# A change to a kernel

A Trainium2 kernel in raw Bass. Each change is traced through the code before it is run; then its result is given, and at the end why.

## The inputs

From the reference program:

~~~python
D_MODEL = 1024
BATCH = 1
SEQ = 512
DEPTH = 1
MEM_LEN = 256
EPS = 1e-6
M_HEADS = 4
M_INNER = 2 * D_MODEL
M_HD = M_INNER // M_HEADS
M_CONV = 4
M_CHUNK = 128
A_HEADS = 8
A_QK = D_MODEL // 16
A_V = 2 * A_QK
A_WIDTH = A_HEADS * A_V
Q_BLOCK = 128
X_HEADS = 4
X_HD = D_MODEL // X_HEADS
X_WIDTH = X_HEADS * X_HD
REL_BUCKETS = 32
REL_MAX_DIST = 128
D_FF = 2816
N_BRANCH = 3
IN_SIZES = [M_INNER, M_INNER, M_HEADS, M_HEADS,
            A_HEADS * 2 * A_QK, A_HEADS * 2 * A_QK, A_WIDTH,
            X_WIDTH, N_BRANCH * D_MODEL]
IN_WIDTH = sum(IN_SIZES)
IN_SPLITS = [int(s) for s in np.cumsum(IN_SIZES)[:-1]]
kernel_name = 'hybrid_mlstm_diffattn_xattn_block'
~~~

The reference program's inputs, by name, type and shape:

~~~text
x: float32 [1, 512, 1024]
mem: float32 [1, 256, 1024]
positions: int32 [512]
rel_bias: float32 [32, 8]
ffn1_norm: float32 [1, 1024]
ffn1_w_gu: float32 [1, 1024, 5632]
ffn1_w_down: float32 [1, 2816, 1024]
mix_norm: float32 [1, 1024]
mem_norm: float32 [1, 1024]
w_in: float32 [1, 1024, 11272]
b_if: float32 [1, 8]
b_gate: float32 [1, 3072]
m_conv_w: float32 [1, 4, 2048]
m_conv_b: float32 [1, 2048]
m_wq: float32 [1, 4, 512, 512]
m_wk: float32 [1, 4, 512, 512]
m_wv: float32 [1, 4, 512, 512]
m_head_norm: float32 [1, 2048]
a_lam_q1: float32 [1, 64]
a_lam_k1: float32 [1, 64]
a_lam_q2: float32 [1, 64]
a_lam_k2: float32 [1, 64]
a_head_norm: float32 [1, 1024]
w_mem_kv: float32 [1, 1024, 2048]
w_branch_m: float32 [1, 2048, 1024]
w_branch_a: float32 [1, 1024, 1024]
w_branch_x: float32 [1, 1024, 1024]
w_out: float32 [1, 1024, 1024]
ffn2_norm: float32 [1, 1024]
ffn2_w_gu: float32 [1, 1024, 5632]
ffn2_w_down: float32 [1, 2816, 1024]
final_norm: float32 [1024]
~~~

## The kernel

This version passes the check below. Parts that the changes do not touch are left out, as marked.

~~~python
from contextlib import ExitStack
import numpy as np
import concourse.bass as bass
from concourse import mybir
F32 = mybir.dt.float32
F32R = mybir.dt.float32r
BF16 = mybir.dt.bfloat16
I32 = mybir.dt.int32
ALU = mybir.AluOpType
ACT = mybir.ActivationFunctionType
AX = mybir.AxisListType
P = 128
S = 512
D = 1024
KD = D // P
NT = S // P
F = 2816
KF = F // P
COLS = 256
EPS = 1e-6
KB = 1024
MEM = 256
MT = MEM // P
M_HEADS = 4
M_HD = 2 * D // M_HEADS
MK = M_HD // P
CHUNKS = S // P
A_HEADS = 8
A_QK = 64
X_HEADS = 4
X_HD = D // X_HEADS
BUCKETS = 32
LAM_INIT = 0.2
A_SCALE = A_QK ** -0.5
X_SCALE = X_HD ** -0.5
# ... lines 36 to 39 left out
C_XM, C_O, C_IF = 0, 2 * D, 4 * D
C_QA = C_IF + 2 * M_HEADS
C_KA, C_VA, C_QX, C_G = C_QA + D, C_QA + 2 * D, C_QA + 3 * D, C_QA + 4 * D
WIDE = 512
# ... lines 44 to 47 left out
        self.reader = [None] * 8
def build(nc, t):
    ctx = ExitStack()
    with ctx:
        def sem(name):
            return ctx.enter_context(nc.semaphore(name))
        base = -(-nc.sbuf_base // 64) * 64
        def at(name, kb, shape, dtype=F32):
            return nc.alloc_sbuf_tensor_at(name, shape, dtype, offset=base + int(kb * KB))
# ... lines 57 to 60 left out
        h_hi = at("h_hi", 64, [P, KD, S], F32R)
        h_lo = at("h_lo", 80, [P, KD, S], F32R)
        merged = at("merged", 96, [P, KD, S])
        ident = at("ident", 112, [P, P])
        ones = at("ones", 112.5, [P, P])
        par = at("par", 113, [P, 176])
        eps_c = at("eps_c", 114, [P, 1])
        smalls = at("smalls", 114.0625, [P, 40])
        mask = at("mask", 114.25, [P, P])
        Z = 115
# ... lines 71 to 107 left out
        g_neg = at("g_neg", Z + 87.5, [M_HEADS, S])
        tokp = at("tokp", Z + 89.5, [P, 4, CHUNKS, M_HEADS])
        m_small = at("m_small", Z + 89.75, [P, 64])
        sel = at("sel", Z + 90.25, [M_HEADS, M_HEADS, P])
        decay = m_small[:, 0:8]
# ... lines 113 to 115 left out
        xm_hi = at("xm_hi", Z + 8.5, [P, MK, S], F32R)
        xm_lo = at("xm_lo", Z + 16.5, [P, MK, S], F32R)
        xc_hi = at("xc_hi", Z + 24.5, [P, MK, S], F32R)
        xc_lo = at("xc_lo", Z + 32.5, [P, MK, S], F32R)
        q_f = at("q_f", Z + 40.5, [P, MK, S])
        k_f = at("k_f", Z + 48.5, [P, MK, S])
# ... lines 122 to 128 stand in the diff
        s_w = at("s_w", Z + 82.5, [P, CHUNKS, P])
        y_f = [at(f"y_f{i}", Z + 80.5 + 2 * i, [P, S]) for i in range(2)]
# ... lines 131 to 137 stand in the diff
        q_a = [at(f"q_a{i}", Z + 16 + 8 * i, [P, 2, S]) for i in range(2)]
        k_a = [at(f"k_a{i}", Z + 20 + 8 * i, [P, 2, S]) for i in range(2)]
        ya_hi = at("ya_hi", Z + 32, [P, KD, S], F32R)
        ya_lo = at("ya_lo", Z + 48, [P, KD, S], F32R)
        bias_sb = [at(f"bias_sb{i}", Z + 64 + 2 * i, [P, S]) for i in range(4)]
        probs = [at(f"probs{i}", Z + 72 + 4 * i, [P, 2, S]) for i in range(2)]
# ... lines 144 to 149 stand in the diff
        memn_lo = at("memn_lo", Z + 8, [P, KD, MEM], F32R)
# ... lines 151 to 156 left out
        yx_hi = at("yx_hi", Z + 48, [P, KD, S], F32R)
        yx_lo = at("yx_lo", Z + 64, [P, KD, S], F32R)
# ... lines 159 to 164 left out
        pair = [ctx.enter_context(nc.psum_tensor(f"pair{i}", [P, 2, S], F32)) for i in range(4)]
        PC = {}
        col = 0
# ... lines 168 to 172 left out
        def pcol(name, k):
            return par[:, PC[name][0] + k:PC[name][0] + k + 1]
# ... lines 175 to 177 left out
        block_done = sem("block_done")
# ... lines 179 to 206 left out
        g_ready = sem("g_ready")
# ... lines 208 to 214 left out
        k_made = sem("k_made")
        v_made = sem("v_made")
        o_made = sem("o_made")
        negm_spread = sem("negm_spread")
        w_arg = sem("w_arg")
# ... lines 220 to 224 left out
        num_ready = sem("num_ready")
        upd_ready = sem("upd_ready")
        c_made = sem("c_made")
        r_made = sem("r_made")
        h_part = sem("h_part")
        h_made = sem("h_made")
# ... lines 231 to 235 left out
        bm_added = sem("bm_added")
        g_sig_made = sem("g_sig_made")
        mg_made = sem("mg_made")
# ... lines 239 to 249 left out
        a_tr_made = sem("a_tr_made")
# ... lines 251 to 253 left out
        a_r = sem("a_r")
        a_y = sem("a_y")
        a_yh = sem("a_yh")
        a_yl = sem("a_yl")
# ... lines 258 to 275 left out
        x_yl = sem("x_yl")
# ... lines 277 to 297 left out
        n_mix = NormSems("n_mix")
# ... lines 299 to 315 stand in the diff
        def _(sp):
# ... lines 317 to 322 left out
            def load_next(src, kts=8, width=COLS):
                load(q.block, q.block % 2, src, kts, width)
                q.block += 1
            def ffn_loads(w_gu, w_down):
# ... lines 327 to 336 left out
                for m in range(4):
                    for k0 in (0, 8, 16):
# ... lines 339 to 353 stand in the diff
                load_next(narrow(t["w_in"], 0, KD, C_XM + h * M_HD + m * COLS))
            xm_load(0, 0)
# ... lines 356 to 371 stand in the diff
            for hp in range(4):
                load_next(narrow(t["w_in"], 0, KD, C_QA + hp * COLS))
# ... lines 374 to 433 left out
        def _(act):
# ... lines 435 to 500 left out
            def next_hi():
                if q.block + 2 < TOTAL:
                    hi_at(q.block + 2, 0)
                q.block += 1
            def done(k=0):
                act.wait_ge(block_done, q.block + 1 + k)
            chain = [0]
            def link(ins):
                chain[0] += 1
                ins.then_inc(chain_a, 1)
                act.wait_ge(chain_a, chain[0])
# ... lines 512 to 533 left out
            def head_act(h):
# ... lines 535 to 537 left out
# ... lines 538 to 562 stand in the diff
                    nc.scalar.activation(h_m[:, c, :], pair[2 + c % 2][:, 1, :], ACT.Copy,
                                         scale=den[:, 8 * (c % 2) + 4:8 * (c % 2) + 5]).then_inc(h_part, 1)
                    if c > 0:
                        act.wait_ge(h_made, 3 * h + c)
# ... lines 567 to 571 left out
                for c in range(CHUNKS):
                    nc.scalar.activation(h_m[:, c, :], h_m[:, c, :], ACT.Copy, scale=sumsq[:, c:c + 1])\
# ... lines 574 to 604 stand in the diff
                        next_hi()
                    next_hi()
                    if m < 3:
                        gate_sigmoid(gate, base, m + 1)
                    if split:
                        act.wait_ge(mg_made, base + m + 1)
                        nc.scalar.activation(mg_hi[:, 2 * m:2 * m + 2, :], merged[:, 2 * m:2 * m + 2, :], ACT.Copy)\
                            .then_inc(mgh_made, 1)
            def attention_act():
# ... lines 614 to 626 left out
                def exps(u):
                    b = u % 2
                    for j in range(2):
                        act.wait_ge(a_shifted, 2 * u + j + 1)
                        nc.scalar.activation(probs[b][:, j, :], probs[b][:, j, :], ACT.Exp,
                                             bias=smalls[:, 8 + 2 * b + j:9 + 2 * b + j], scale=A_SCALE,
                                             accum_out=smalls[:, 12 + 2 * b + j:13 + 2 * b + j]).then_inc(a_exp, 1)
# ... lines 634 to 644 stand in the diff
                    act.wait_ge(a_y, e + 1)
                    nc.scalar.activation(ya_hi[:, e, :], y_af[:, :], ACT.Copy).then_inc(a_yh, 1)
# ... lines 647 to 744 left out
            ffn_act(ffn[0], n_mix, bias=True)
            norm_hi(n_mix)
# ... lines 747 to 753 stand in the diff
            cross_act()
            merge_act(2, 8, split=True)
# ... lines 756 to 764 left out
        def _(dve):
# ... lines 766 to 833 left out
            def next_lo():
                if q.block + 2 < TOTAL:
                    lo_at(q.block + 2, 0)
                q.block += 1
            def done(k=0):
                dve.wait_ge(block_done, q.block + 1 + k)
            chain = [0]
            def link(ins):
                chain[0] += 1
                ins.then_inc(chain_d, 1)
                dve.wait_ge(chain_d, chain[0])
# ... lines 845 to 880 left out
            def gates_dve():
# ... lines 882 to 904 left out
                for c in range(2):
                    ins = v.tensor_scalar(dec_diag[:, c, :], ident[0:M_HEADS, 0:M_HEADS], dec_row[:, c:c + 1], None,
                                          ALU.mult)
                ins.then_inc(g_diag, 1)
# ... lines 909 to 923 stand in the diff
                    dve.wait_ge(chain_d, chain[0])
                for e in range(MK):
# ... lines 926 to 934 left out
                else:
                    chain[0] += 1
                    ins.then_inc(chain_d, 1)
# ... lines 938 to 963 stand in the diff
                dve.wait_ge(w_made, h + 1)
# ... lines 965 to 994 stand in the diff
                        link(v.scalar_tensor_tensor(out=d[:, 0:1], in0=small[:, 5:6],
                                                    scalar=tokp[:, 1, c, h:h + 1], in1=d[:, 1:2],
# ... lines 997 to 1000 left out
                    if c > 0:
                        dve.wait_ge(r_made, g + 1)
                        link(v.tensor_tensor(d[:, 5:6], d[:, 4:5], tokp[:, 1, c, h:h + 1], ALU.mult))
                        dve.wait_ge(h_part, g + 1)
# ... lines 1005 to 1011 stand in the diff
                        dve.wait_ge(yml_made, MK * h + e - 1)
                    v.scalar_tensor_tensor(out=y_f[e % 2][:, :], in0=pair[2 + e // 2][:, e % 2, :],
                                           scalar=pcol("m_head_norm", MK * h + e), in1=o_sig[:, e, :],
                                           op0=ALU.mult, op1=ALU.mult).then_inc(yf_made, 1)
# ... lines 1016 to 1023 stand in the diff
                    done()
                    for j in range(2):
                        ms = merged[:, 4 * m + 2 * j:4 * m + 2 * j + 2, :]
# ... lines 1027 to 1034 left out
            def y_lo(h, e):
# ... lines 1036 to 1050 stand in the diff
                    dve.wait_ge(g_sig_made, base + m + 1)
                    link(v.tensor_tensor(g_tmp[:, :, :], g_sig[:, :, :], pair[2 * (m % 2) + 1][:, :, :], ALU.mult))
                    v.tensor_tensor(ms, ms, g_tmp[:, :, :], ALU.add).then_inc(mg_made, 1)
                    next_lo()
                    if split:
                        dve.wait_ge(mgh_made, m + 1)
                        v.tensor_tensor(mg_lo[:, 2 * m:2 * m + 2, :], ms,
                                        mg_hi[:, 2 * m:2 * m + 2, :].bitcast(F32), ALU.subtract).then_inc(mgl_made, 1)
            def attention_dve():
# ... lines 1060 to 1071 left out
                def shifts(u):
# ... lines 1073 to 1077 left out
                    for j in range(2):
# ... lines 1079 to 1081 left out
                        v.tensor_scalar(smalls[:, 8 + 2 * b + j:9 + 2 * b + j], top, -A_SCALE, None, ALU.mult)\
# ... lines 1083 to 1091 stand in the diff
                    v.tensor_tensor(ya_lo[:, e, :], y_af[:, :], ya_hi[:, e, :].bitcast(F32), ALU.subtract)\
                        .then_inc(a_yl, 1)
                shifts(0)
                for u in range(4 * A_HEADS):
# ... lines 1096 to 1103 left out
                    v.scalar_tensor_tensor(out=probs[b][:, 0, :], in0=probs[b][:, 1, :], scalar=r[:, 1:2],
                                           in1=probs[b][:, 0, :], op0=ALU.mult, op1=ALU.add).then_inc(a_mixed, 1)
                    if u % 4 == 1 and e >= 0:
# ... lines 1107 to 1117 stand in the diff
                        dve.wait_ge(mem_turned, k // 4 + 1)
                    v.tensor_scalar(memn_f[:, k, :], pair[2 + k // 4][:, k // 2 % 2, k % 2 * MEM:(k % 2 + 1) * MEM],
                                    pcol("mem_norm", k), None, ALU.mult).then_inc(memn_made, 1)
# ... lines 1121 to 1165 left out
            norm_split(n_mix, "mix_norm")
# ... lines 1167 to 1177 stand in the diff
            dve.wait_ge(n_fin.r_made, 1)
# ... lines 1179 to 1184 left out
        def _(pe):
# ... lines 1186 to 1268 left out
            def claim(bank):
                if q.reader[bank]:
                    pe.wait_ge(*q.reader[bank])
            def claim_pair(k, sem_, value):
                claim(2 * k)
                claim(2 * k + 1)
                q.reader[2 * k] = q.reader[2 * k + 1] = (sem_, value)
            def next_narrow(k, xs_hi, xs_lo, reader, cols=None, ready=None):
                claim_pair(k, *reader)
                pe.wait_ge(lo_made, q.block + 1)
                out = pair[k] if cols is None else pair[k][:, :, 0:cols]
                narrow_block(q.block % 2, out, xs_hi, xs_lo, 0, KD, True, True, ready)
                q.block += 1
# ... lines 1282 to 1287 left out
            def wide_features(k, xs_hi, xs_lo):
                wh, wl = wide_slot()
                for m in range(4):
                    for kt in range(4):
                        mm = product(pair[k + m // 2][:, m % 2, :], wh[:, kt, m * P:(m + 1) * P],
                                     wl[:, kt, m * P:(m + 1) * P], xs_hi[:, kt, :], xs_lo[:, kt, :],
                                     kt == 0, kt == 3)
                mm.then_inc(block_done, 1)
            def wide_tokens(k, xs_hi, xs_lo, x0, tiles, first, last):
                wh, wl = wide_slot()
                for a in range(tiles):
                    out = pair[k + a // 2][:, a % 2, :]
                    for kt in range(4):
                        xh = xs_hi[:, x0 + kt, a * P:(a + 1) * P]
                        nc.tensor.matmul(out, xh, wh[:, kt, :], start=first and kt == 0, stop=False)
                        nc.tensor.matmul(out, xh, wl[:, kt, :], start=False, stop=False)
                        mm = nc.tensor.matmul(out, xs_lo[:, x0 + kt, a * P:(a + 1) * P], wh[:, kt, :],
                                              start=False, stop=last and kt == 3)
                mm.then_inc(block_done, 1)
            def gates_pe():
# ... lines 1308 to 1312 left out
                for j in range(2):
                    c0 = j * M_HEADS
                    for k in range(KD):
                        if j == 0:
                            pe.wait_ge(n_mix.ready, k + 1)
                        mm = product(pair[0][:, j, :], wh[:, k, c0:c0 + P], wl[:, k, c0:c0 + P],
                                     h_hi[:, k, :], h_lo[:, k, :], k == 0, k == KD - 1)
# ... lines 1320 to 1376 stand in the diff
                    if c < CHUNKS - 1:
# ... lines 1378 to 1393 left out
                                                  start=True, stop=True)
# ... lines 1395 to 1424 stand in the diff
                        mm = nc.tensor.transpose(pair[2 + e // 2][:, e % 2, c * P:(c + 1) * P],
                                                 h_m[:, c, e * P:(e + 1) * P], ident[:, :])
# ... lines 1427 to 1432 stand in the diff
                    for k in range(2):
                        claim_pair(2 * m + k, bm_added, 4 * h + 2 * m + k + 1)
                    wide_features(2 * m, ym_hi, ym_lo)
            def filler(reader):
# ... lines 1437 to 1440 left out
                for piece in range(4):
# ... lines 1442 to 1448 left out
                    if piece == 3:
# ... lines 1450 to 1462 stand in the diff
                    if m == 0:
                        pe.wait_ge(*ready)
                    next_narrow(2 * (m % 2) + 1, xs_hi, xs_lo, (mg_made, base + m + 1))
            def attention_pe():
# ... lines 1467 to 1479 left out
                def scores(u):
                    hh, qt, hb = (u // 4) % 2, u % 4, (u // 8) % 2
                    b = u % 2
                    if u < 2:
                        claim(4 + 2 * b)
                        claim(5 + 2 * b)
                    else:
                        pe.wait_ge(a_shifted, 2 * (u - 2) + 2)
                    if u % 8 == 0:
                        pe.wait_ge(qa_made, u // 8 + 1)
                        pe.wait_ge(ka_made, u // 8 + 1)
                    for j in range(2):
                        r = slice(j * A_QK, (j + 1) * A_QK)
                        mm = nc.tensor.matmul(pair[2 + b][:, j, :], q_a[hb][r, hh, qt * P:(qt + 1) * P],
                                              k_a[hb][r, hh, :], start=True, stop=True)
                    mm.then_inc(a_scored, 1)
                next_narrow(0, h_hi, h_lo, (qa_made, 1))
                next_narrow(1, h_hi, h_lo, (ka_made, 1))
# ... lines 1498 to 1533 stand in the diff
                                                 probs[u % 2][:, 0, k * P:(k + 1) * P], ident[:, :])
# ... lines 1535 to 1537 left out
                for k in range(KD):
                    for a in range(MT):
                        col = (k % 2) * MEM + a * P
                        mm = nc.tensor.transpose(pair[2 + k // 4][:, k // 2 % 2, col:col + P],
                                                 mem_tok[:, a, k * P:(k + 1) * P], ident[:, :])
# ... lines 1543 to 1550 stand in the diff
# ... lines 1551 to 1558 left out
                def scores(u):
                    h, qt = u // 4, u % 4
                    if u < 2:
                        claim(4 + u)
                        claim(6 + u)
                    else:
                        pe.wait_ge(x_exp, u - 1)
                    if qt == 0:
                        pe.wait_ge(qx_made, h + 1)
                    for k in range(2):
                        mm = nc.tensor.matmul(pair[2][:, u % 2, 0:MEM], q_x[:, 2 * h + k, qt * P:(qt + 1) * P],
                                              k_x[:, 2 * h + k, :], start=k == 0, stop=k == 1)
                    mm.then_inc(x_scored, 1)
                def head_out(h):
                    pe.wait_ge(x_tr_made, 4 * h + 4)
                    claim_pair(X_OUT_PAIR[h], x_yl, h + 1)
                    for j in range(2):
                        for a in range(MT):
                            mm = nc.tensor.matmul(pair[X_OUT_PAIR[h]][:, j, :],
                                                  v_x[:, a, (2 * h + j) * P:(2 * h + j + 1) * P],
# ... lines 1579 to 1592 stand in the diff
# ... lines 1593 to 1614 left out
            ffn_pe(ffn[0], n_ffn[0], n_mix, bias=True)
# ... lines 1616 to 1626 stand in the diff
                for half in range(2):
                    pe.wait_ge(n_fin.raw_made, 4 * half + 4)
# ... lines 1629 to 1662 left out
~~~

## The check

Each version is built for the chip and then run in the instruction-level simulator with its race detector on. The run must end, and the outputs must be finite and agree with the reference within bounds. A version can fail by a data race, a semaphore race, a deadlock, NaN or inf, wrong values, a read of memory that it has not written, or a refusal by the build. The simulator fills memory that was never written with NaN and refuses most reads of bytes that still belong to an earlier tile.

## Change 1, to the kernel above

~~~diff
--- before.py
+++ after.py
@@ -122,7 +122,7 @@
         v_f = at("v_f", Z + 56.5, [P, CHUNKS, M_HD])
         conv = at("conv", Z + 64.5, [P, MK, S])
         k_ws = at("k_ws", Z + 32.5, [P, CHUNKS - 1, M_HD])
-        c_st = at("c_st", Z + 24.5, [P, MK, M_HD])
+        c_st = [at(f"c_st{i}", Z + (24.5, 16.5)[i], [P, MK, M_HD]) for i in range(2)]
         h_m = at("h_m", Z + 64.5, [P, CHUNKS, M_HD])
         o_sig = at("o_sig", Z + 72.5, [P, MK, S])
         w_in_tr = at("w_in_tr", Z + 80.5, [P, CHUNKS, P])
@@ -131,7 +131,7 @@
         h_sq = at("h_sq", Z + 84.5, [P, S])
         ym_hi = at("ym_hi", Z + 40.5, [P, MK, S], F32R)
         ym_lo = at("ym_lo", Z + 48.5, [P, MK, S], F32R)
-        n_st = m_small[:, 8:12]
+        n_st = [m_small[:, 8:12], m_small[:, 32:36]]
         sumsq = m_small[:, 12:16]
         den = m_small[:, 16:32]
         va = at("va", Z, [P, NT, D])
@@ -144,6 +144,7 @@
         o_sq = at("o_sq", Z + 80, [P, S])
         y_af = at("y_af", Z + 82, [P, S])
         a_tr = at("a_tr", Z + 84, [P, NT, S])
+        g_sig_m = at("g_sig_m", Z, [P, KD, S])
         g_sig = at("g_sig", Z + 84, [P, 2, S])
         g_tmp = at("g_tmp", Z + 88, [P, 2, S])
         memn_hi = at("memn_hi", Z, [P, KD, MEM], F32R)
@@ -299,17 +300,18 @@
         n_fin = NormSems("n_fin")
         ffn = [FfnSems(f"ffn{i}") for i in range(2)]
         block = ctx.enter_context(nc.Block())
+        O_PAIR = (2, 0)
         KT_BANK = (5, 7, 6)
         DOWN_PAIR = (2, 0, 2, 0)
-        A_FILL = (1, 1, 1, 1, 2, 1, 1, 0)
-        QA_UNIT, KA_UNIT = 3, 6
-        X_FILL = (2, 1, 1, 0)
-        QX_UNIT = 2
+        A_FILL = (2, 1, 1, 2, 1, 1, 0, 0)
+        QA_UNIT, KA_UNIT = 2, 5
+        X_FILL = (2, 2, 0, 0)
+        QX_UNIT = 1
         X_OUT_PAIR = (1, 0, 1, 1)
         TOTAL = 2 * 34 + 1 + HEAD_BLOCKS * M_HEADS + 4 + 4 + 20 + 20
         MERGES = 12
         def inter(c):
-            return pair[0][:, 0, :] if c == CHUNKS - 1 else pair[2][:, 0, :]
+            return pair[1][:, 0, :] if c == CHUNKS - 1 else pair[2][:, 0, :]
         def narrow(w, k0, kts, c0):
             return w[k0 * P:(k0 + kts) * P, bass.ds(c0, COLS)].rearrange("(k p) c -> p k c", p=P)
         @block.sync
@@ -339,15 +341,14 @@
                         load_next(narrow(w_down, k0, min(8, KF - k0), m * COLS), min(8, KF - k0))
             def wide(w, k0, c0):
                 return w[k0 * P:(k0 + 4) * P, c0:c0 + WIDE].rearrange("(k p) c -> p k c", p=P)
+            def gate_load(gate, m):
+                load_next(narrow(t["w_in"], 0, KD, C_G + gate * D + m * COLS))
             def branch_loads(w, gate):
-                def gate_load(m):
-                    load_next(narrow(t["w_in"], 0, KD, C_G + gate * D + m * COLS))
-                gate_load(0)
+                gate_load(gate, 0)
                 for m in range(4):
                     if m < 3:
-                        gate_load(m + 1)
-                    if w is not None:
-                        load_next(narrow(w, 0, KD, m * COLS))
+                        gate_load(gate, m + 1)
+                    load_next(narrow(w, 0, KD, m * COLS))
             ffn_loads(t["ffn1_w_gu"], t["ffn1_w_down"])
             load_next(narrow(t["w_in"], 0, KD, C_IF))
             def xm_load(h, m):
@@ -356,16 +357,19 @@
             xm_load(0, 1)
             for h in range(M_HEADS):
                 load_next(t["m_wv"][h].rearrange("(k p) c -> p k c", p=P), 4, WIDE)
+                load_next(narrow(t["w_in"], 0, KD, C_O + h * M_HD))
+                for w in ("m_wk", "m_wq"):
+                    load_next(t[w][h].rearrange("(k p) c -> p k c", p=P), 4, WIDE)
+                load_next(narrow(t["w_in"], 0, KD, C_O + h * M_HD + COLS))
                 for m in range(2):
-                    load_next(narrow(t["w_in"], 0, KD, C_O + h * M_HD + m * COLS))
-                for w in ("m_wq", "m_wk"):
-                    load_next(t[w][h].rearrange("(k p) c -> p k c", p=P), 4, WIDE)
-                if h < M_HEADS - 1:
-                    xm_load(h + 1, 0)
-                    xm_load(h + 1, 1)
+                    if h < M_HEADS - 1:
+                        xm_load(h + 1, m)
+                    else:
+                        gate_load(0, m)
                 for m in range(2):
                     load_next(wide(t["w_branch_m"], h * MK, m * WIDE), 4, WIDE)
-            branch_loads(None, 0)
+            gate_load(0, 2)
+            gate_load(0, 3)
             for nh in range(2):
                 for kh in range(2):
                     load_next(wide(t["w_in"], 4 * kh, C_VA + nh * WIDE), 4, WIDE)
@@ -538,25 +542,30 @@
                 act.wait_ge(conv_made, h + 1)
                 link(nc.scalar.activation(conv[:, :, :], conv[:, :, :], ACT.Silu))
                 nc.scalar.activation(xc_hi[:, :, :], conv[:, :, :], ACT.Copy).then_inc(xc_made, 1)
+                def o_act(m):
+                    nc.scalar.activation(o_sig[:, 2 * m:2 * m + 2, :], pair[O_PAIR[m]][:, :, :], ACT.Sigmoid)\
+                        .then_inc(o_made, 1)
                 done()
                 for j in range(2):
-                    nc.scalar.activation(v_f[:, 2 * j:2 * j + 2, :], pair[2 + j][:, :, :], ACT.Copy).then_inc(v_made, 1)
+                    nc.scalar.activation(v_f[:, 2 * j:2 * j + 2, :], pair[j][:, :, :], ACT.Copy).then_inc(v_made, 1)
                 next_hi()
-                for m in range(2):
-                    done()
-                    nc.scalar.activation(o_sig[:, 2 * m:2 * m + 2, :], pair[m][:, :, :], ACT.Sigmoid).then_inc(o_made, 1)
-                    next_hi()
+                done()
+                o_act(0)
+                next_hi()
+                next_hi()
                 done()
                 for j in range(2):
                     nc.scalar.activation(q_f[:, 2 * j:2 * j + 2, :], pair[2 + j][:, :, :], ACT.Copy).then_inc(q_made, 1)
                 next_hi()
-                next_hi()
                 act.wait_ge(w_arg, h + 1)
                 nc.scalar.activation(w_in_tr[:, :, :], w_in_tr[:, :, :], ACT.Exp).then_inc(w_made, 1)
+                done()
+                o_act(1)
                 for c in range(CHUNKS - 1):
                     act.wait_ge(kt_ready, 3 * h + c + 1)
                     nc.scalar.activation(k_ws[:, c, :], pair[KT_BANK[c] // 2][:, KT_BANK[c] % 2, :], ACT.Copy,
                                          scale=tokp[:, 3, c, h:h + 1]).then_inc(kws_made, 1)
+                next_hi()
                 for c in range(CHUNKS):
                     g = CHUNKS * h + c
                     act.wait_ge(r_made, g + 1)
@@ -574,31 +583,35 @@
                         .then_inc(hn_made, 1)
                 if h < M_HEADS - 1:
                     xm_act(h + 1, 0)
+                else:
+                    gate_m_act(0)
                 for e in range(MK):
                     act.wait_ge(yf_made, MK * h + e + 1)
                     nc.scalar.activation(ym_hi[:, e, :], y_f[e % 2][:, :], ACT.Copy).then_inc(ymh_made, 1)
                 if h < M_HEADS - 1:
                     xm_act(h + 1, 1)
+                else:
+                    gate_m_act(1)
                 next_hi()
+                next_hi()
+            def gate_m_act(m):
+                done()
+                for j in range(2):
+                    ins = nc.scalar.activation(g_sig_m[:, 2 * m + j, :], pair[m % 2][:, j, :], ACT.Sigmoid,
+                                               bias=pcol("b_gate", 2 * m + j))
+                ins.then_inc(g_sig_made, 1)
                 next_hi()
             def memory_act():
                 for k in range(KD):
                     act.wait_ge(memn_made, k + 1)
                     nc.scalar.activation(memn_hi[:, k, :], memn_f[:, k, :], ACT.Copy).then_inc(memh_made, 1)
             def gate_sigmoid(gate, base, m):
-                if base + m >= 1:
-                    act.wait_ge(mg_made, base + m)
+                act.wait_ge(mg_made, base + m)
                 for j in range(2):
                     ins = nc.scalar.activation(g_sig[:, j, :], pair[2 * (m % 2)][:, j, :], ACT.Sigmoid,
                                                bias=pcol("b_gate", 8 * gate + 2 * m + j))
                 ins.then_inc(g_sig_made, 1)
             def merge_act(gate, base, split=False):
-                if not gate:
-                    for m in range(4):
-                        done()
-                        gate_sigmoid(gate, base, m)
-                        next_hi()
-                    return
                 gate_sigmoid(gate, base, 0)
                 for m in range(4):
                     if m < 3:
@@ -634,11 +647,12 @@
                 def head_square(e):
                     act.wait_ge(a_out, e + 1)
                     if e:
-                        act.wait_ge(a_y, e)
+                        act.wait_ge(a_yl, e)
+                    nc.scalar.activation(y_af[:, :], pair[1][:, 1, :], ACT.Copy)
                     nc.scalar.activation(o_sq[:, :], pair[1][:, 1, :], ACT.Square).then_inc(a_sq, 1)
                 def head_rms(e):
                     act.wait_ge(a_sum, e + 1)
-                    link(nc.scalar.activation(o_sq[:, :], pair[1][:, 0, :], ACT.Ln, bias=eps_c[:, 0:1],
+                    link(nc.scalar.activation(o_sq[:, :], pair[1][:, 1, :], ACT.Ln, bias=eps_c[:, 0:1],
                                               scale=1.0 / P))
                     nc.scalar.activation(o_sq[:, :], o_sq[:, :], ACT.Exp, scale=-0.5).then_inc(a_r, 1)
                 def head_hi(e):
@@ -747,7 +761,8 @@
             gates_act()
             for h in range(M_HEADS):
                 head_act(h)
-            merge_act(0, 0)
+            gate_m_act(2)
+            gate_m_act(3)
             attention_act()
             memory_act()
             merge_act(1, 4)
@@ -909,15 +924,14 @@
                 link(v.memset(xm_f[:, :, 0:3], 0.0))
             def gates_turn_dve():
                 dve.wait_ge(g_turned, 1)
-                nc.vector.tensor_copy(decay, pair[1][:, 1, 0:8])
-                nc.vector.tensor_copy(tokp[:, :, :, :].rearrange("p a c h -> p (a c h)"), pair[1][:, 0, 0:64])\
+                nc.vector.tensor_copy(decay, pair[3][:, 1, 0:8])
+                nc.vector.tensor_copy(tokp[:, :, :, :].rearrange("p a c h -> p (a c h)"), pair[3][:, 0, 0:64])\
                     .then_inc(g_ready, 1)
-            def xm_dve(h, m):
+            def xm_lo_dve(h, m):
                 dve.wait_ge(xmh_made, 2 * h + m + 1)
                 nc.vector.tensor_tensor(xm_lo[:, 2 * m:2 * m + 2, :], xm_f[:, 2 * m:2 * m + 2, 3:3 + S],
                                         xm_hi[:, 2 * m:2 * m + 2, :].bitcast(F32), ALU.subtract)\
                     .then_inc(xml_made, 1)
-                next_lo()
             def conv_tap(h, tap):
                 v = nc.vector
                 if tap != 3:
@@ -938,26 +952,27 @@
             def head_dve(h):
                 v = nc.vector
                 if h == 0:
-                    xm_dve(0, 0)
-                    xm_dve(0, 1)
+                    for m in range(2):
+                        xm_lo_dve(0, m)
+                        next_lo()
                     for tap in (3, 0, 1, 2):
                         conv_tap(0, tap)
                 dve.wait_ge(xc_made, h + 1)
                 v.tensor_tensor(xc_lo[:, :, :], conv[:, :, :], xc_hi[:, :, :].bitcast(F32), ALU.subtract)\
                     .then_inc(xcl_made, 1)
+                next_lo()
                 if h == 0:
-                    next_lo()
                     gates_turn_dve()
-                for _ in range(3 if h == 0 else 4):
-                    next_lo()
+                next_lo()
                 done()
                 for j in range(2):
                     v.tensor_scalar(k_f[:, 2 * j:2 * j + 2, :], pair[j][:, :, :], M_HD ** -0.5, None, ALU.mult)\
                         .then_inc(k_made, 1)
                 next_lo()
+                next_lo()
                 dve.wait_ge(negm_spread, h + 1)
                 for c in range(CHUNKS):
-                    ins = v.scalar_tensor_tensor(out=w_in_tr[:, c, :], in0=pair[3][:, 0, c * P:(c + 1) * P],
+                    ins = v.scalar_tensor_tensor(out=w_in_tr[:, c, :], in0=pair[1][:, 0, c * P:(c + 1) * P],
                                                  scalar=tokp[:, 0, c, h:h + 1], in1=mask[:, :],
                                                  op0=ALU.add, op1=ALU.add)
                 ins.then_inc(w_arg, 1)
@@ -965,30 +980,34 @@
                 dve.wait_ge(sc_ready, h + 1)
                 v.tensor_tensor(s_w[:, :, :], pair[2][:, 0, :].rearrange("p (c t) -> p c t", c=CHUNKS),
                                 w_in_tr[:, :, :], ALU.mult).then_inc(sw_made, 1)
+                next_lo()
                 small = pair[3][:, 0, :]
                 for c in range(CHUNKS):
                     g = CHUNKS * h + c
                     d = den[:, 8 * (c % 2):8 * (c % 2) + 8]
-                    if c > 0:
-                        dve.wait_ge(num_ready, g + 1)
                     if c < CHUNKS - 1:
+                        new_c, old_c = c_st[c % 2], c_st[1 - c % 2]
+                        new_n, old_n = n_st[c % 2], n_st[1 - c % 2]
+                        if c == 2:
+                            dve.wait_ge(num_ready, g)
                         for half in range(2):
                             dve.wait_ge(upd_ready, 2 * (3 * h + c) + half + 1)
-                            cs = c_st[:, 2 * half:2 * half + 2, :]
+                            hs = slice(2 * half, 2 * half + 2)
                             dk = decay[:, (c - 1) * M_HEADS + h:(c - 1) * M_HEADS + h + 1] if c else None
                             if half:
                                 if c == 0:
-                                    v.tensor_copy(n_st, small[:, 0:MK])
+                                    v.tensor_copy(new_n, small[:, 0:MK])
                                 else:
-                                    v.scalar_tensor_tensor(out=n_st, in0=n_st, scalar=dk, in1=small[:, 0:MK],
+                                    v.scalar_tensor_tensor(out=new_n, in0=old_n, scalar=dk, in1=small[:, 0:MK],
                                                            op0=ALU.mult, op1=ALU.add)
                             if c == 0:
-                                v.tensor_copy(cs, pair[half][:, :, :]).then_inc(c_made, 1)
+                                v.tensor_copy(new_c[:, hs, :], pair[half][:, :, :]).then_inc(c_made, 1)
                             else:
-                                v.scalar_tensor_tensor(out=cs, in0=cs, scalar=dk, in1=pair[half][:, :, :],
-                                                       op0=ALU.mult, op1=ALU.add).then_inc(c_made, 1)
+                                v.scalar_tensor_tensor(out=new_c[:, hs, :], in0=old_c[:, hs, :], scalar=dk,
+                                                       in1=pair[half][:, :, :], op0=ALU.mult, op1=ALU.add)\
+                                    .then_inc(c_made, 1)
+                    dve.wait_ge(num_ready, g + 1)
                     if c == 0:
-                        dve.wait_ge(num_ready, g + 1)
                         link(v.tensor_copy(d[:, 0:1], small[:, 4:5]))
                     else:
                         link(v.tensor_copy(d[:, 1:2], small[:, 4:5]))
@@ -1005,7 +1024,7 @@
                         v.scalar_tensor_tensor(out=h_m[:, c, :], in0=inter(c), scalar=d[:, 5:6],
                                                in1=h_m[:, c, :], op0=ALU.mult, op1=ALU.add).then_inc(h_made, 1)
                 if h < M_HEADS - 1:
-                    xm_dve(h + 1, 0)
+                    xm_lo_dve(h + 1, 0)
                 for e in range(MK):
                     dve.wait_ge(h_turned, MK * h + e + 1)
                     if e >= 2:
@@ -1016,8 +1035,11 @@
                     if e > 0:
                         y_lo(h, e - 1)
                 y_lo(h, MK - 1)
+                next_lo()
                 if h < M_HEADS - 1:
-                    xm_dve(h + 1, 1)
+                    xm_lo_dve(h + 1, 1)
+                next_lo()
+                if h < M_HEADS - 1:
                     conv_tap(h + 1, 3)
                     conv_tap(h + 1, 0)
                 for m in range(2):
@@ -1036,15 +1058,17 @@
                 dve.wait_ge(ymh_made, MK * h + e + 1)
                 nc.vector.tensor_tensor(ym_lo[:, e, :], y_f[e % 2][:, :], ym_hi[:, e, :].bitcast(F32), ALU.subtract)\
                     .then_inc(yml_made, 1)
-            def merge_dve(gate, base, split=False):
+            def merge_m_dve():
+                for m in range(4):
+                    ms = merged[:, 2 * m:2 * m + 2, :]
+                    dve.wait_ge(g_sig_made, m + 1)
+                    nc.vector.tensor_tensor(ms, ms, g_sig_m[:, 2 * m:2 * m + 2, :], ALU.mult).then_inc(mg_made, 1)
+                    if m >= 2:
+                        next_lo()
+            def merge_dve(base, split=False):
                 v = nc.vector
                 for m in range(4):
                     ms = merged[:, 2 * m:2 * m + 2, :]
-                    if gate == 0:
-                        dve.wait_ge(g_sig_made, base + m + 1)
-                        v.tensor_tensor(ms, ms, g_sig[:, :, :], ALU.mult).then_inc(mg_made, 1)
-                        next_lo()
-                        continue
                     if m < 3:
                         next_lo()
                     done()
@@ -1083,9 +1107,7 @@
                             .then_inc(a_shifted, 1)
                 def head_y(e):
                     dve.wait_ge(a_r, e + 1)
-                    if e:
-                        dve.wait_ge(a_yl, e)
-                    v.scalar_tensor_tensor(out=y_af[:, :], in0=pair[1][:, 1, :], scalar=par[:, 168 + e:169 + e],
+                    v.scalar_tensor_tensor(out=y_af[:, :], in0=y_af[:, :], scalar=par[:, 168 + e:169 + e],
                                            in1=o_sq[:, :], op0=ALU.mult, op1=ALU.mult).then_inc(a_y, 1)
                 def head_lo(e):
                     dve.wait_ge(a_yh, e + 1)
@@ -1107,11 +1129,12 @@
                         head_y(e)
                     if u % 4 == 2 and e >= 0:
                         head_lo(e)
-                    if u % 8 == QA_UNIT:
+                    if u % 8 == QA_UNIT + 1:
                         next_lo()
                     if u % 8 == KA_UNIT and hp < 3:
                         done()
                         v.tensor_copy(k_a[(hp + 1) % 2][:, :, :], pair[0][:, :, :]).then_inc(ka_made, 1)
+                    if u % 8 == KA_UNIT + 1 and hp < 3:
                         next_lo()
                 for k in range(KD):
                     if k % 4 == 0:
@@ -1167,11 +1190,11 @@
             gates_dve()
             for h in range(M_HEADS):
                 head_dve(h)
-            merge_dve(0, 0)
+            merge_m_dve()
             attention_dve()
-            merge_dve(1, 4)
+            merge_dve(4)
             cross_dve()
-            merge_dve(2, 8, split=True)
+            merge_dve(8, split=True)
             out_dve()
             norm_split(n_ffn[1], "ffn2_norm")
             ffn_dve(ffn[1])
@@ -1320,57 +1343,59 @@
                 mm.then_inc(block_done, 1)
                 q.block += 1
             def gates_turn_pe():
-                claim_pair(1, g_ready, 1)
+                claim_pair(3, g_ready, 1)
                 pe.wait_ge(g_diag, 1)
-                nc.tensor.matmul(pair[1][:, 1, 0:8], ones[0:M_HEADS, :],
+                nc.tensor.matmul(pair[3][:, 1, 0:8], ones[0:M_HEADS, :],
                                  dec_diag[:, :, :].rearrange("p c h -> p (c h)"), start=True, stop=True)
                 pe.wait_ge(g_exp, 2)
                 for a in range(4):
                     for c in range(CHUNKS):
                         col = (a * CHUNKS + c) * M_HEADS
-                        mm = nc.tensor.transpose(pair[1][:, 0, col:col + M_HEADS],
+                        mm = nc.tensor.transpose(pair[3][:, 0, col:col + M_HEADS],
                                                  g_rows[:, a, c * P:(c + 1) * P], ident[0:M_HEADS, 0:M_HEADS])
                 mm.then_inc(g_turned, 1)
             def head_pe(h):
                 if h == 0:
                     for m in range(2):
                         next_narrow(m, h_hi, h_lo, (xmh_made, m + 1))
+                def chunk(c):
+                    return slice(c * P, (c + 1) * P)
                 pe.wait_ge(xml_made, 2 * h + 2)
                 for k in range(2):
-                    claim_pair(2 + k, v_made, 2 * h + k + 1)
-                wide_tokens(2, xm_hi, xm_lo, 0, NT, True, True)
+                    claim_pair(k, v_made, 2 * h + k + 1)
+                wide_tokens(0, xm_hi, xm_lo, 0, NT, True, True)
                 if h == 0:
                     gates_turn_pe()
-                for m in range(2):
-                    next_narrow(m, h_hi, h_lo, (o_made, 2 * h + m + 1))
+                next_narrow(O_PAIR[0], h_hi, h_lo, (o_made, 2 * h + 1))
                 pe.wait_ge(xcl_made, h + 1)
+                for k in range(2):
+                    claim_pair(k, k_made, 2 * h + k + 1)
+                wide_features(0, xc_hi, xc_lo)
                 for k in range(2):
                     claim_pair(2 + k, q_made, 2 * h + k + 1)
                 wide_features(2, xc_hi, xc_lo)
-                for k in range(2):
-                    claim_pair(k, k_made, 2 * h + k + 1)
-                wide_features(0, xc_hi, xc_lo)
-                claim(6)
+                claim(2)
                 if h == 0:
                     pe.wait_ge(consts_made, 8)
-                nc.tensor.matmul(pair[3][:, 0, :], sel[:, h, :], g_neg[:, :], start=True, stop=True)\
+                nc.tensor.matmul(pair[1][:, 0, :], sel[:, h, :], g_neg[:, :], start=True, stop=True)\
                     .then_inc(negm_spread, 1)
-                for bank in (4, 5, 7, 0, 1, 2, 3):
+                q.reader[2] = (w_arg, h + 1)
+                next_narrow(O_PAIR[1], h_hi, h_lo, (o_made, 2 * h + 2))
+                claim(3)
+                for bank in (4, 5, 6, 7):
                     claim(bank)
-                def chunk(c):
-                    return slice(c * P, (c + 1) * P)
                 for c in range(CHUNKS):
                     for k in range(MK):
                         mm = nc.tensor.matmul(pair[2][:, 0, chunk(c)], k_f[:, k, chunk(c)], q_f[:, k, chunk(c)],
                                               start=k == 0, stop=k == MK - 1)
                 mm.then_inc(sc_ready, 1)
                 for c in range(CHUNKS - 1):
-                    if KT_BANK[c] == 6:
-                        pe.wait_ge(w_arg, h + 1)
                     for k in range(MK):
                         mm = nc.tensor.transpose(pair[KT_BANK[c] // 2][:, KT_BANK[c] % 2, k * P:(k + 1) * P],
                                                  k_f[:, k, chunk(c)], ident[:, :])
                     mm.then_inc(kt_ready, 1)
+                for bank in range(4):
+                    claim(bank)
                 small = pair[3][:, 0, :]
                 for c in range(CHUNKS):
                     g = CHUNKS * h + c
@@ -1395,30 +1420,32 @@
                         mm.then_inc(upd_ready, 1)
                     if c == 0:
                         pe.wait_ge(sw_made, h + 1)
-                    else:
+                    elif c > 1:
+                        pe.wait_ge(h_part, g - 1)
+                    nc.tensor.matmul(pair[2 + c % 2][:, 1, :], s_w[:, c, :], v_f[:, c, :], start=True, stop=True)
+                    if c > 0:
+                        pe.wait_ge(c_made, 2 * (3 * h + c))
                         if c == 2:
                             pe.wait_ge(h_made, 3 * h + 1)
-                        if c == CHUNKS - 1:
-                            pe.wait_ge(c_made, 6 * (h + 1))
-                            pe.wait_ge(r_made, g)
                         for k in range(MK):
-                            nc.tensor.matmul(inter(c), q_f[:, k, chunk(c)], c_st[:, k, :], start=k == 0,
+                            nc.tensor.matmul(inter(c), q_f[:, k, chunk(c)], c_st[(c - 1) % 2][:, k, :], start=k == 0,
                                              stop=k == MK - 1)
-                    if c == 0:
-                        pe.wait_ge(c_made, 2 * 3 * h + 2)
+                    if c < CHUNKS - 1:
+                        pe.wait_ge(c_made, 2 * (3 * h + c) + 2)
+                    else:
+                        pe.wait_ge(r_made, g)
                     if c > 0:
                         for k in range(MK):
-                            nc.tensor.matmul(small[:, 5:6], q_f[:, k, chunk(c)], n_st[:, k:k + 1], start=k == 0,
-                                             stop=k == MK - 1)
-                    if c > 1:
-                        pe.wait_ge(h_part, g - 1)
-                    nc.tensor.matmul(small[:, 4:5], s_w[:, c, :], ones[:, 0:1], start=True, stop=True)
-                    nc.tensor.matmul(pair[2 + c % 2][:, 1, :], s_w[:, c, :], v_f[:, c, :], start=True, stop=True)\
+                            nc.tensor.matmul(small[:, 5:6], q_f[:, k, chunk(c)], n_st[(c - 1) % 2][:, k:k + 1],
+                                             start=k == 0, stop=k == MK - 1)
+                    nc.tensor.matmul(small[:, 4:5], s_w[:, c, :], ones[:, 0:1], start=True, stop=True)\
                         .then_inc(num_ready, 1)
-                q.reader[0] = (h_made, 3 * (h + 1))
-                q.reader[1] = q.reader[2] = q.reader[3] = (c_made, 6 * (h + 1))
+                q.reader[0] = q.reader[1] = q.reader[3] = (c_made, 6 * (h + 1))
+                q.reader[2] = (h_made, 3 * (h + 1))
                 if h < M_HEADS - 1:
                     next_narrow(0, h_hi, h_lo, (xmh_made, 2 * h + 3))
+                else:
+                    next_narrow(0, h_hi, h_lo, (g_sig_made, 1))
                 pe.wait_ge(hn_made, CHUNKS * (h + 1))
                 for e in range(MK):
                     for c in range(CHUNKS):
@@ -1427,6 +1454,8 @@
                     mm.then_inc(h_turned, 1)
                 if h < M_HEADS - 1:
                     next_narrow(1, h_hi, h_lo, (xmh_made, 2 * h + 4))
+                else:
+                    next_narrow(1, h_hi, h_lo, (g_sig_made, 2))
                 pe.wait_ge(yml_made, MK * (h + 1))
                 q.reader[4] = q.reader[5] = q.reader[6] = q.reader[7] = None
                 for m in range(2):
@@ -1450,13 +1479,9 @@
                         mm.then_inc(block_done, 1)
                         q.block += 1
                     yield
-            def merge_pe(gate, base, xs_hi, xs_lo, ready=None):
+            def merge_pe(base, xs_hi, xs_lo, ready):
                 def gate_block(m):
                     next_narrow(2 * (m % 2), h_hi, h_lo, (g_sig_made, base + m + 1))
-                if not gate:
-                    for m in range(4):
-                        gate_block(m)
-                    return
                 for m in range(4):
                     if m < 3:
                         gate_block(m + 1)
@@ -1498,36 +1523,34 @@
                 def head_out(e):
                     pe.wait_ge(a_tr_made, 4 * e + 4)
                     if e:
-                        pe.wait_ge(a_y, e)
+                        pe.wait_ge(a_r, e)
                     for k in range(NT):
                         mm = nc.tensor.matmul(pair[1][:, 1, :], va[:, k, e * P:(e + 1) * P], a_tr[:, k, :],
                                               start=k == 0, stop=k == NT - 1)
                     mm.then_inc(a_out, 1)
-                def head_sum(e, turned):
-                    pe.wait_ge(a_tr_made, turned)
+                def head_sum(e):
                     pe.wait_ge(a_sq, e + 1)
-                    nc.tensor.matmul(pair[1][:, 0, :], ones[:, :], o_sq[:, :], start=True, stop=True)\
+                    nc.tensor.matmul(pair[1][:, 1, :], ones[:, :], o_sq[:, :], start=True, stop=True)\
                         .then_inc(a_sum, 1)
                 claim(2)
                 claim(3)
                 scores(0)
+                scores(1)
                 for u in range(4 * A_HEADS):
                     hp, e = u // 8, u // 4 - 1
                     if u % 8 == 0:
                         readers = [(0, qa_made, hp + 2), (0, ka_made, hp + 2)] if hp < 3 else [(0, g_sig_made, 5)]
                         pieces = (None for r in readers for _ in filler(r))
-                    if u + 1 < 4 * A_HEADS:
-                        scores(u + 1)
-                    if u % 4 == 1 and e >= 0:
-                        head_sum(e, u)
                     for _ in range(A_FILL[u % 8]):
                         next(pieces, None)
                     if u % 4 == 0 and e >= 0:
                         head_out(e)
+                    if u % 4 == 1 and e >= 0:
+                        head_sum(e)
+                    if u + 2 < 4 * A_HEADS:
+                        scores(u + 2)
                     pe.wait_ge(a_mixed, u + 1)
-                    if u % 4 == 1 and e >= 0:
-                        pe.wait_ge(a_r, e + 1)
-                    elif u:
+                    if u:
                         pe.wait_ge(a_tr_made, u)
                     for k in range(NT):
                         mm = nc.tensor.transpose(pair[1][:, 0, k * P:(k + 1) * P],
@@ -1543,8 +1566,9 @@
                     if k % 4 == 3:
                         mm.then_inc(mem_turned, 1)
                 head_out(A_HEADS - 1)
-                head_sum(A_HEADS - 1, 4 * A_HEADS)
-                q.reader[2] = q.reader[3] = (a_y, A_HEADS)
+                head_sum(A_HEADS - 1)
+                q.reader[2] = (a_tr_made, 4 * A_HEADS)
+                q.reader[3] = (a_r, A_HEADS)
                 q.reader[4] = q.reader[5] = (memn_made, 4)
                 q.reader[6] = q.reader[7] = (memn_made, KD)
             def cross_pe():
@@ -1579,14 +1603,15 @@
                                                   p_tr[:, a, :], start=a == 0, stop=a == MT - 1)
                     mm.then_inc(x_out, 1)
                 scores(0)
+                scores(1)
                 for u in range(4 * X_HEADS):
                     if u % 4 == 0:
                         h = u // 4
                         pieces = filler(((h + 1) % 2, qx_made, h + 2) if h < X_HEADS - 1 else (0, g_sig_made, 9))
-                    if u + 1 < 4 * X_HEADS:
-                        scores(u + 1)
                     for _ in range(X_FILL[u % 4]):
                         next(pieces)
+                    if u + 2 < 4 * X_HEADS:
+                        scores(u + 2)
                     if u % 4 == 0 and u:
                         head_out(u // 4 - 1)
                     pe.wait_ge(x_norm, u + 1)
@@ -1616,11 +1641,12 @@
             gates_pe()
             for h in range(M_HEADS):
                 head_pe(h)
-            merge_pe(0, 0, None, None)
+            for m in range(2, 4):
+                next_narrow(m % 2, h_hi, h_lo, (g_sig_made, m + 1))
             attention_pe()
-            merge_pe(1, 4, ya_hi, ya_lo, (a_yl, A_HEADS))
+            merge_pe(4, ya_hi, ya_lo, (a_yl, A_HEADS))
             cross_pe()
-            merge_pe(2, 8, yx_hi, yx_lo, (x_yl, X_HEADS))
+            merge_pe(8, yx_hi, yx_lo, (x_yl, X_HEADS))
             out_pe()
             ffn_pe(ffn[1], n_ffn[1], n_fin)
             for a in range(NT):
~~~

### Trace

1. Hunks in order.
 - `c_st` becomes two tiles, at Z+24.5 and Z+16.5 (8 KB each). `n_st` becomes `m_small[:, 8:12]` and `[:, 32:36]`. `g_sig_m` is new at Z, 16 KB.
 - `O_PAIR`, `A_FILL`, `X_FILL` and the units change. `inter(3)` moves to bank 2.
 - Loads: order per head is now V, O0, Wk, Wq, O1, two xm (or gate 0/1), two branch.
 - ACT: V is read from pairs 0/1; O1 comes after the exp; `gate_m_act` replaces merge 0 and drops its `mg_made` wait; `head_square` also copies to `y_af`; the sum moves to bank 3.
 - DVE: `next_lo` calls move; gate turns use pair 3; negm is in bank 2; the chunk loop is reordered; `merge_m_dve` is new.
 - PE: `head_pe`, the chunk loop, attention and cross scores run two ahead.

2. Block count. Old: 2 + 4·5 + 6 + 8 + 4 = 40. New: 2 + 4·5 + 6 + 2 + 8 + 2 = 40, so TOTAL holds. PE consumes V, O0, k, q, O1, narrow 0, narrow 1, two branch blocks, which is the load order. ACT and DVE each advance nine per head, taking the omitted `xm_act` and branch loop as one per block. The orders agree.

3. Do the head's early banks collide? V claims pairs 0/1 (`v_made`), O0 pair 2, k pairs 0/1 after `v_made`, q pairs 2/3 after `o_made` and, in head 0, `g_ready`. Negm takes bank 2 by `claim(2)` on `k_made`, then `q.reader[2] = (w_arg, h + 1)`. O1 takes pair 0 after `k_made`. Scores take bank 4 after `q_made`. Updates start after the loop over banks 0 to 3, covering O1 and negm. Every handover has its claim.

4. Overlays. `c_st[1]` lies on `xm_lo`: V has read it before any update, and `xm_lo_dve(h + 1, 0)` follows DVE's last `num_ready`, which follows `inter(2)`. `c_st[0]` lies on `xc_hi`, read by the k and q products before. `g_sig_m` lies on `xm_f` and `xm_hi`; with head 3 these are finished before `gate_m_act(0)`. Whether columns 32:36 of `m_small` are free depends on omitted lines 113 to 115.

5. Chunk loop. At c=0, DVE writes `c_st[0]`, then reads column 4 after `num_ready` 4h+1. At c=1, it writes `c_st[1]`; PE's `inter(1)` waits `c_made` 6h+2. At c=2, DVE rewrites `c_st[0]` only after `num_ready` 4h+2, behind `inter(1)`. `inter(3)` in bank 2 waits `c_made` 6h+6, so DVE has left the bank. Bank 6 columns 4 and 5 are written after `c_made` 2(3h+c)+2, or `r_made` 4h+3 for c=3, so DVE is not reading that bank. Numerators alternate banks 5 and 7, with `h_part` g-1 from c=2. The guard before the next update's writes to bank 6 sits in omitted lines. No cycle appears: update c=2 needs only num 1.

6. Attention. Fills of 2+1+1 finish QA at unit 2, and 2+1+1 finish KA at unit 5; `scores(8)` is issued at unit 6 and needs both. The last `hp` has one reader and `next(pieces, None)`. `scores(u + 2)` waits `a_shifted` 2u+2, which concerns unit u, already scored. `y_af`: ACT copies, DVE scales after `a_r`, ACT reads after `a_y`, DVE after `a_yh`, and the next copy waits `a_yl`. Bank 3: the sum follows `a_sq`; the next `head_out` waits `a_r`, after Ln. That closes.

7. Cross. Four fills at units 0 and 1 match four yields; `scores(4)` at unit 2 needs `qx_made` 2, made at unit 1. At unit 8 the fill on pair 1 waits `x_yl` 1, whose head output was issued at unit 4. No circular wait.

8. Does `va`, at Z, overwrite `g_sig_m` before merge reads it? The last V halves need `lo_made`, and `merge_m_dve` issues the lo of the second V block after the m=3 multiply. VectorE is strict FIFO, and products need that lo, so an accumulated V half follows the multiply.

9. Does `merge_m_dve` see `merged` finished? In head 3 the branch loop's adds into `ms` give `bm_added` 13 (features 0,1), 14 (2,3), 15 (4,5), 16 (6,7). Merge then does `dve.wait_ge(g_sig_made, m + 1)` and multiplies `ms` in place. Producer and consumer are both DVE: a read-after-write on one engine.

10. How was it ordered before? Gate 0 went to pair 0, whose claim waited `bm_added` 13, so `g_sig_made` 1 implied that add. Later sigmoids did `act.wait_ge(mg_made, base + m)`, so multiply 1 was behind multiply 0's completion, and on a FIFO engine behind all adds. The whole chain was closed by semaphores.

11. Now? Gates 0 and 1 are computed inside head 3, by `next_narrow(0, ..., (g_sig_made, 1))` and its partner, before `wide_features(2 * m, ...)`. Their sigmoids fire before the branch products exist. So `g_sig_made` 1 and 2 say nothing of adds 13 and 14, and `gate_m_act` carries no `mg_made` wait. For m=2, gate 2's pair 0 claim gives add 13, and its lo, issued at the branch-0 `next_lo`, gives add 14, while features 4,5 come from add 15. For m=3, gate 3's lo follows add 16, so that one is ordered.

12. Does anything else close multiply 0? `done()` before the second branch adds waits on PE's product, which does not depend on add 13. The `next_lo` after it waits for nothing printed that depends on the adds. The Trainium skill's VectorE page says the drain does not make a same-engine read-after-write safe and that a semaphore is the remedy; it also reports that one intervening DVE op removed the stale read in its measurement. Here other adds and lo work lie between, so values would likely be right. Yet the printed code itself waits in such places: `conv_tap` does `dve.wait_ge(chain_d, chain[0])` even with other DVE work between taps, and `link` guards `g_tmp`. Whether omitted lines 1027 to 1034 link the adds cannot be seen.

13. Weighing. Banks, overlays, block order and unit schedules hold on the printed lines. The one access whose order was removed is DVE's read of `merged` in `merge_m_dve` for m=0, 1 and 2, on every schedule, with no semaphore on the adds' completion. A race detector that follows semaphores would report it; wrong values are less likely because of the distance. The forecast is a data race, with real doubt over how intervening DVE work counts.

Verdict before the run: it fails with a data race (chance of passing: 42 in 100).

### Result

The version failed with a data race.

~~~text
RaceCondition: Single-core race (core 0)
READ(merged_58) without proper synchronization with prior op WRITE(merged_58) which is DVE instruction #512, but this READ is only synchronized with DVE instructions through #511.
Prior Instruction I-2860 : DVE TensorTensor wait:S[block_done]>=72 out=[dt.float32@merged_58_set:[[4096, 128], [1, 1024]]] in=[dt.float32@merged_58_set:[[4096, 128], [1, 1024]], dt.float32@pair0_set:[[1024, 128], [1, 1024]]] op=AluOpType.add  update:S[bm_added]++1
Current Instruction I-2870 : DVE TensorTensor wait:S[g_sig_made]>=1 out=[dt.float32@merged_58_set:[[4096, 128], [1, 1024]]] in=[dt.float32@merged_58_set:[[4096, 128], [1, 1024]], dt.float32@g_sig_m_148_set:[[4096, 128], [1, 1024]]] op=AluOpType.mult  update:S[mg_made]++1
~~~

## Trying a fix

Step 11 found it. The message's prior write is the TensorTensor add updating bm_added, DVE #512; I-2870 is multiply 0, which waits for g_sig_made 1 and is covered only through #511. One wait for all sixteen increments of bm_added before the loop also orders multiplies 1 and 2.

~~~diff
--- before.py
+++ after.py
@@ -1060,4 +1060,5 @@
                     .then_inc(yml_made, 1)
             def merge_m_dve():
+                dve.wait_ge(bm_added, 4 * M_HEADS)
                 for m in range(4):
                     ms = merged[:, 2 * m:2 * m + 2, :]
~~~

Four increments per head bring bm_added to 16, and all precede this wait in DVE's queue, so it can be met and leaves no later increment uncounted. The multiplies then start after every add has completed. No count of blocks changes. The remaining risk is a second fault in the attention or cross schedule, which runs later and rests partly on left-out lines; on the printed lines its waits close. Chance of passing: 80 in 100.

The patched version passed the check.

The run confirms that the check passes with the wait; no run was made on a chip. The patch cures the fault. It makes multiply 0 wait for 16 where 13 would do, though Vector's queue already put all the adds first; `dve.wait_ge(bm_added, 4 * (M_HEADS - 1) + m + 1)` inside the loop is the finer place (not run). The claims in `head_pe` print four increments of `bm_added` per head; that each comes from an add rests on left-out lines, since head 0 may write `merged` without adding.

## Why change 1 failed

The deciding rule comes from the message: a Vector read of bytes that an earlier Vector instruction wrote needs a wait or an explicit drain that shows that write complete, and queue order does not count.

In the passing kernel gate 0 ran after the branch and claimed pair 0 on `bm_added` 13, so its sigmoid implied the add; `mg_made` waits covered the rest.

On a chip, harm is unlikely (not run). The Trainium skill's VectorE page says the drain does not make such a read safe, but that one intervening Vector op removed the stale read it measured. Three further adds lie between here.

The trace in hindsight. The forecast was right. Steps 9 to 11 decided it, and they hold. The block count of 40 in step 2 agrees with the message: 34 + 1 + 2 + 27 + 8 = 72, head 3's first branch block.

Step 12's doubt is settled: intervening Vector work does not satisfy the checker, and no unseen link protects the add. Steps 4, 5 and 12 rested partly on left-out lines; step 11 took the place of the branch's `next_lo` from them too. The m=1 and m=2 pairs of step 11 are not named by the message; the wait for 16 covers both, so the patched version lacks them.

To carry over. When a producer of one operand is moved ahead of other work, list what its semaphore used to imply about the other operand. To pass the race detector, a Vector read of bytes that an earlier Vector instruction wrote, in place or not, needs an explicit drain between the two or a wait that implies, directly or through other engines, that the write is complete.
